# A change to a kernel

A Trainium2 kernel in raw Bass. Each change is traced through the code before it is run; then its result is given, and at the end why.

## The inputs

From the reference program:

~~~python
D_MODEL = 1024
BATCH = 1
SEQ = 256
DEPTH = 1
CONV_WIDTH = 512
CONV_K = 3
N_HEADS = 8
HEAD_DIM = 64
V_DIM = 2 * HEAD_DIM
ATTN_QK = N_HEADS * 2 * HEAD_DIM
ATTN_V = N_HEADS * V_DIM
Q_BLOCK = 128
N_BUCKETS = 32
MAX_DISTANCE = 128
N_EXPERTS = 32
TOP_K = 4
D_EXPERT = D_MODEL
SWIGLU_ALPHA = 1.702
SWIGLU_LIMIT = 7.0
MOE_BLOCK = 256
D_IN = 3 * CONV_WIDTH + 2 * ATTN_QK + ATTN_V + 2 * D_MODEL
EPS = 1e-6
kernel_name = "hybrid_conv_diffattn_moe_adaln_block"
_drawn_inputs = setup_inputs
def setup_inputs(seed: int = 0) -> dict:
    key = jax.random.key(seed)
    ks = jax.random.split(key, 32)
    f32 = jnp.float32
    L = DEPTH
    def nrm(k, shape, scale):
        return jax.random.normal(k, shape, f32) * scale
    return {
        'x': nrm(ks[0], (BATCH, SEQ, D_MODEL), 1.0),
        'c': nrm(ks[1], (BATCH, D_MODEL), 1.0),
        'w_ada': nrm(ks[2], (L, D_MODEL, 6 * D_MODEL), 0.5 * D_MODEL ** -0.5),
        'b_ada': nrm(ks[3], (L, 6 * D_MODEL), 0.02),
        'norm1_g': 1.0 + nrm(ks[4], (L, D_MODEL), 0.02),
        'norm2_g': 1.0 + nrm(ks[5], (L, D_MODEL), 0.02),
        'w_in': nrm(ks[6], (L, D_MODEL, D_IN), D_MODEL ** -0.5),
        'conv_w': nrm(ks[7], (L, CONV_K, CONV_WIDTH), CONV_K ** -0.5),
        'conv_b': nrm(ks[8], (L, CONV_WIDTH), 0.02),
        'w_out_conv': nrm(ks[9], (L, CONV_WIDTH, D_MODEL), CONV_WIDTH ** -0.5),
        'lambda_q1': nrm(ks[10], (L, HEAD_DIM), 0.1),
        'lambda_k1': nrm(ks[11], (L, HEAD_DIM), 0.1),
        'lambda_q2': nrm(ks[12], (L, HEAD_DIM), 0.1),
        'lambda_k2': nrm(ks[13], (L, HEAD_DIM), 0.1),
        'subln_g': 1.0 + nrm(ks[14], (L, V_DIM), 0.02),
        'w_o_attn': nrm(ks[15], (L, ATTN_V, D_MODEL), ATTN_V ** -0.5),
        'w_merge': nrm(ks[16], (L, D_MODEL, D_MODEL), D_MODEL ** -0.5),
        'w_router': nrm(ks[17], (L, D_MODEL, N_EXPERTS), D_MODEL ** -0.5),
        'b_router': nrm(ks[18], (L, N_EXPERTS), 0.01),
        'w_gate_up': nrm(ks[19], (L, N_EXPERTS, D_MODEL, 2 * D_EXPERT), D_MODEL ** -0.5),
        'b_gate_up': nrm(ks[20], (L, N_EXPERTS, 2 * D_EXPERT), 0.02),
        'w_down': nrm(ks[21], (L, N_EXPERTS, D_EXPERT, D_MODEL), D_EXPERT ** -0.5),
        'b_down': nrm(ks[22], (L, N_EXPERTS, D_MODEL), 0.02),
        'rel_bias_table': nrm(ks[23], (N_BUCKETS, N_HEADS), 0.5),
        'normf_g': 1.0 + nrm(ks[24], (D_MODEL,), 0.02),
    }
def setup_inputs(seed=0):
    import zlib
    import numpy as np
    out = dict(_drawn_inputs(seed))
    spreads = {}
    factors = {'norm1_g': 4.313,
     'norm2_g': 27.712,
     'conv_b': 57.152,
     'lambda_q1': 200.0,
     'lambda_q2': 200.0,
     'subln_g': 179.748,
     'b_router': 56.64,
     'b_gate_up': 64.0,
     'b_down': 200.0,
     'normf_g': 24.77,
     'lambda_k2': 6.813,
     'rel_bias_table': 7.046}
    for name, (base, spread) in spreads.items():
        noise = np.random.default_rng([zlib.crc32(name.encode()), seed]).standard_normal(out[name].shape)
        drawn = base * np.exp(spread * noise) if base else spread * noise
        out[name] = __import__('jax').numpy.asarray(drawn.astype(out[name].dtype))
    for name, factor in factors.items():
        out[name] = (out[name] * factor).astype(out[name].dtype)
    return out
~~~

## The kernel

This version passes the check below. Parts that the changes do not touch are left out, as marked.

~~~python
import math
from contextlib import ExitStack
import numpy as np
import concourse.bass as bass
from concourse import mybir
F32 = mybir.dt.float32
F32R = mybir.dt.float32r
I32 = mybir.dt.int32
ALU = mybir.AluOpType
ACT = mybir.ActivationFunctionType
AX = mybir.AxisListType.X
P = 128
D = 1024
S = 256
KD = D // P
T = S // P
CONV = 512
KC = CONV // P
H = 8
HD = 64
VD = 2 * HD
NB = 32
MAX_DISTANCE = 128
E = 32
TOPK = 4
F = 1024
CAP = 64
# ... lines 28 to 30 left out
LAM_INIT = 0.8 - 0.6 * math.exp(-0.3 * 0)
MASKED = -3.0e38
TAKEN = 3.0e38
SLOT = 2048
# ... lines 35 to 37 left out
ROUNDS = -(-S // CAP)
CATCH_UP = 8
# ... lines 40 to 49 stand in the diff
             GA0: 4608, GA1: 5120, GB0: 5632, GB1: 6144}
CHUNKS = [(p, j) for j in range(2) for p in (Q0, K0, V0)]
# ... lines 52 to 54 left out
ADA_FROM = 3
STREAM = [("w", n) for n in range(ADA_FROM)]
# ... lines 57 to 61 left out
STAGE, WIDE, WIDE_UNTIL = 3, 5, 16
BUFFER, BEFORE, USES = {}, {}, {}
# ... lines 64 to 66 left out
for _n in range(len(STREAM)):
    _wide = _wide and not (STREAM[_n][0] == "w" and STREAM[_n][1] > WIDE_UNTIL)
    _b = min(range(WIDE if _wide else STAGE), key=lambda b: _last.get(b, -1))
    BEFORE[_n] = _last.get(_b)
# ... lines 71 to 77 stand in the diff
         13: [("att", 6)], 14: [("att", 7)], 15: [("att", 8)], 16: [("att", 9)], 17: [("att", 10)],
         19: [("modt", 0)], 20: [("modt", 1)], 21: [("modt", 2)], 22: [("modt", 3)]}
# ... lines 80 to 83 left out
        self.eng, self.sem, self.n, self.base = eng, sem, 0, None
    def value(self):
        return self.n if self.base is None else self.base + self.n
    def done(self, ins):
        self.n += 1
        return ins.then_inc(self.sem, 1)
    def wait(self):
        self.eng.wait_ge(self.sem, self.value())
def dap(ap, offset, dims):
    return bass.AP(tensor=ap.tensor, offset=ap.offset + offset, ap=dims)
# ... lines 94 to 98 left out
def block_kernel(nc, x, c, w_ada, b_ada, norm1_g, norm2_g, w_in, conv_w, conv_b, w_out_conv,
# ... lines 100 to 102 left out
    with ExitStack() as ctx:
# ... lines 104 to 112 left out
        def sem(name):
            return ctx.enter_context(nc.semaphore(name))
        x_sb = sb("x_sb", T * D)[:, :].rearrange("p (t n) -> p t n", t=T)
# ... lines 116 to 127 left out
        r_work = sb("r_work", 2756)
        r_cu = sb("r_cu", 1544)
        cst = sb("cst", NCONST)
# ... lines 131 to 138 left out
        stage = [at(f"stage{n}", o, SLOT) for n, o in enumerate([*o_stage, o_gate, o_gate + 8192])]
        w_hi = [at(f"w_hi{n}", o_w[2 * n], SLOT, F32R)[:, :].rearrange("p (k n) -> p k n", k=4) for n in range(2)]
        w_lo = [at(f"w_lo{n}", o_w[2 * n + 1], SLOT, F32R)[:, :].rearrange("p (k n) -> p k n", k=4) for n in range(2)]
        x_hi = at("x_hi", o_hh, 2048, F32R)[:, :].rearrange("p (k n) -> p k n", k=KD)
        x_lo = at("x_lo", o_hl, 2048, F32R)[:, :].rearrange("p (k n) -> p k n", k=KD)
# ... lines 144 to 148 left out
        r_bada = at("r_bada", o_bp, 2048)
        ada_first = [at(f"ada_first{n}", o, SLOT)
                     for n, o in enumerate([o_oh, o_ol, o_k, o_gb, o_bias, o_oh, o_ol, o_k])]
# ... lines 152 to 154 left out
        xn = r_xn[:, :].rearrange("p (t n) -> p t n", t=T)
        hT = r_ht[:, :].rearrange("p (k n) -> p k n", k=KD)
# ... lines 157 to 166 left out
        bias_t = r_bias[:, :].rearrange("p (h n) -> p h n", h=H)
# ... lines 168 to 174 stand in the diff
        hot = r_conv[0:NB, 128:512]
        g_sb = r_conv[0:H, 512:896]
        rows = r_conv[0:NVEC, 896:1024]
        cs32 = r_cu[:, 1288:1544].rearrange("p (k n) -> p k n", k=KD)
        lam_rows = r_conv[0:1, 1280:1536].rearrange("p (a n) -> p a n", a=4)
        table = r_conv[0:NB, 1536:1544]
        lam_s = r_conv[0:1, 1544:1552]
        csig = r_conv[:, 1552:1560]
# ... lines 183 to 196 left out
        aT = r_work[:, 2240:2752].rearrange("p (c n) -> p c n", c=4)
        ident = cst[:, C_ID:C_ID + 128]
        tri = cst[:, C_TRI:C_TRI + 128]
# ... lines 200 to 205 stand in the diff
            used_small[0] += n
            assert used_small[0] <= NSMALL
            return small[:, used_small[0] - n:used_small[0]]
        vecT = piece(NVEC)
        modT = piece(48)
        a1 = piece(KD)
        a2 = piece(KD)
        wr = piece(KD * E).rearrange("p (k n) -> p k n", k=KD)
        wra = piece(KD * E).rearrange("p (k n) -> p k n", k=KD)
        wsh = piece(E)
        brb = piece(E)
        stat = piece(8)
# ... lines 218 to 221 left out
        nlam = piece(1)
# ... lines 223 to 241 left out
        ps = ctx.enter_context(nc.psum_tensor("ps", [P, 8, 512], F32))
        scratch = nc.dram_tensor("bias_rows", (H, 384), F32, kind="Internal").ap()
        first_landed = [sem(f"first{n}_landed") for n in range(KD)]
        stage_landed = [sem(f"stage{n}_landed") for n in range(WIDE)]
        slot_landed = [sem(f"slot{n}_landed") for n in range(NSLOT + TWICE)]
        ada_used, up_used, down_used = sem("ada_used"), sem("up_used"), sem("down_used")
        x_landed, rows_landed, ada_b_landed = sem("x_landed"), sem("rows_landed"), sem("ada_b_landed")
        ada_rest_landed = sem("ada_rest_landed")
        bada_cleared = sem("bada_cleared")
        bias_in, bias_out, bias_back = sem("bias_in"), sem("bias_out"), sem("bias_back")
        wr_landed, late_landed, nf_landed = sem("wr_landed"), sem("late_landed"), sem("nf_landed")
        vec_turned, vec_ready = sem("vec_turned"), sem("vec_ready")
        c_ready, lam_landed, lam_exp, lam_ready, lam_out = (sem("c_ready"), sem("lam_landed"), sem("lam_exp"),
                                                          sem("lam_ready"), sem("lam_out"))
        csig_ready = sem("csig_ready")
        g_made, g_ready, bias_whole = sem("g_made"), sem("g_ready"), sem("bias_whole")
        sumsq, xn_ready, x_turned = sem("sumsq"), sem("xn_ready"), sem("x_turned")
        xT_act, xT_dve = sem("xT_act"), sem("xT_dve")
        mod_ready, mod_turned, modT_ready = sem("mod_ready"), sem("mod_turned"), sem("modT_ready")
        gate_rows, gates_ready, a1_ready = sem("gate_rows"), sem("gates_ready"), sem("a1_ready")
        half_done, hi_ready, lo_ready = sem("half_done"), sem("hi_ready"), sem("lo_ready")
        h_hi_ready, h_lo_ready, conv_hi, conv_lo = sem("h_hi_ready"), sem("h_lo_ready"), sem("conv_hi"), sem("conv_lo")
# ... lines 264 to 291 left out
        r_x_ready, r_o_ready, r_x1_ready, r_fin_ready = (
            sem("r_x_ready"), sem("r_o_ready"), sem("r_x1_ready"), sem("r_fin_ready"))
        dve_step, act_step, pool_step = sem("dve_step"), sem("act_step"), sem("pool_step")
        def slot(j, parity):
            return NSLOT + j if j < TWICE and parity else j
# ... lines 297 to 303 stand in the diff
        def wait_front_used(eng, what):
            if what[0] == "ada":
                eng.wait_ge(ada_used, KD * what[1] + what[2] + 1)
            else:
                eng.wait_ge(lo_ready, what[1] + 1)
        def wait_product(eng, p, h):
            eng.wait_ge(half_done, 2 * LAST_CHUNK[p] + h + 1)
        def panel_bank(p, h):
            return 2 * p + h if p in (Q0, K0, V0) else h
        def wait_evacuated(eng, p, h):
            eng.wait_ge(bank_free[h], p + 1)
# ... lines 315 to 325 stand in the diff
                w = {OC0: w_out_conv, OC1: w_out_conv, WO0: w_o_attn, WO1: w_o_attn, MG0: w_merge, MG1: w_merge}[p]
                w, col = w[0].rearrange("(k p) n -> p k n", p=P), 512 * (p in (OC1, WO1, MG1))
            return w[:, 4 * j:4 * j + 4, col:col + 512]
        block = ctx.enter_context(nc.Block())
        @block.sync
        def _(sp):
            def load_slot(j, e, parity):
                n = slot(j, parity)
                if j < UP_SLOTS:
                    sp.dma_start(expert[n][:, :], w_gate_up[0, e, P * j:P * j + P, :]).then_inc(slot_landed[n], 16)
                else:
                    d = (j - UP_SLOTS) * 2 * P
                    src = w_down[0, e, d:d + 2 * P, :].rearrange("(k p) n -> p k n", p=P)
                    sp.dma_start(expert[n][:, :].rearrange("p (k n) -> p k n", k=2), src).then_inc(slot_landed[n], 16)
# ... lines 340 to 380 stand in the diff
                    sp.wait_ge(conv_lo, 1)
                elif early == 4:
                    wait_product(sp, OC1, 1)
                elif early == 5:
                    wait_evacuated(sp, OC1, 1)
# ... lines 386 to 427 left out
        def _(pool):
            own = Steps(pool, pool_step)
            def root(dst, src, n, t=0):
                w = slice(t, t + src.shape[1])
                own.done(nc.gpsimd.tensor_scalar(padded[:, w], src, 1.0 / n, EPS, ALU.mult, ALU.add))
                own.wait()
                return nc.gpsimd.tensor_tensor(dst, padded[:, w], minus_half[:, w], ALU.pow)
            def root_of_halves(t):
                own.done(nc.gpsimd.tensor_tensor(stat[:, 4 + t:5 + t], stat[:, 4 + t:5 + t], stat[:, 6 + t:7 + t],
# ... lines 437 to 443 stand in the diff
            pool.wait_ge(bias_back, 16)
            nc.gpsimd.affine_select(out=bias_t, in_=bias_t, compare_op=ALU.is_ge, fill=MASKED, base=2 * P - 1,
                                    pattern=[[0, H], [-1, S]], channel_multiplier=-1).then_inc(bias_whole, 1)
# ... lines 447 to 460 left out
            for t in range(T):
                nc.gpsimd.tensor_copy(acc[:, t, :], x_sb[:, t, :]).then_inc(acc_started, 1)
# ... lines 463 to 465 left out
        @block.tensor
# ... lines 467 to 521 stand in the diff
                elif p in (WO0, WO1):
                    hi, lo = o_hi, o_lo
                    pe.wait_ge(oT_ready, H)
                else:
                    hi, lo = x_hi, x_lo
                    pe.wait_ge(m_lo, 2 * j + 2)
                pe.wait_ge(lo_ready, n + 1)
                wh, wl = w_hi[n % 2], w_lo[n % 2]
# ... lines 530 to 544 stand in the diff
                                 for k in range(4) for x_part, w_part in ((hi, wh), (hi, wl), (lo, wh))]
                        groups = [parts]
                    else:
                        groups = []
                        for blk in range(2):
                            col = (2 * h + blk) * P
                            groups.append([(ps[:, bank, blk * S:blk * S + S], w_part[:, k, col:col + P],
                                            x_part[:, 4 * j + k, :])
                                           for k in range(4) for w_part, x_part in ((wh, hi), (wh, lo), (wl, hi))])
                    for group in groups:
                        for i, (out_ap, lhs, rhs) in enumerate(group):
# ... lines 556 to 561 stand in the diff
                    half = n // 4
                    for p in (Q0, K0) if half == 0 else (Q1, K1):
# ... lines 564 to 594 left out
                if 3 <= n <= H + 2:
# ... lines 596 to 599 left out
                    for t in range(T):
                        mm = pe.transpose(ps[:, 7, t * P:t * P + P], o_n[:, t, :], ident)
# ... lines 602 to 616 stand in the diff
                    r = 32 * (g + half)
                    mm = pe.matmul(ps[:, 6 + half, :], ones[r:r + 1, :], mod[b][r:r + 1, :], start=True, stop=True)
# ... lines 619 to 635 left out
            for n in range(len(CHUNKS)):
# ... lines 637 to 646 stand in the diff
                    else:
                        mod_step(step)
                if n == ROUTER_BIAS:
                    pe.wait_ge(wra_ready, 1)
                    pe.wait_ge(gates_ready, 2)
                    pe.matmul(ps[:, 7, 0:E], ones, wsh, start=True, stop=True).then_inc(bias_r_done, 1)
# ... lines 653 to 770 left out
        def _(act):
# ... lines 772 to 779 left out
            for t in range(T):
                act.wait_ge(x_landed, 16 * T)
                act.activation(xn[:, t, :], x_sb[:, t, :], ACT.Square, accum_out=stat[:, t:t + 1]).then_inc(sumsq, 1)
            act.wait_ge(vec_ready, 1)
# ... lines 784 to 800 stand in the diff
            def split(n):
                wait_chunk(act, ("w", n))
                if n >= 2:
                    act.wait_ge(half_done, 2 * (n - 2) + 2)
                src = front_chunk(STREAM.index(("w", n)))[0][:, :].rearrange("p (k n) -> p k n", k=4)
                act.activation(w_hi[n % 2], src, ACT.Copy).then_inc(hi_ready, 1)
# ... lines 807 to 831 left out
            def attention(n):
# ... lines 833 to 845 left out
                if 2 <= n <= H + 1:
                    act.wait_ge(pv_done, n - 1)
                    for t in range(T):
                        ins = own.done(act.activation(junk[:, 0:P], ps[:, 5, t * P:t * P + P], ACT.Square,
                                                      accum_out=oss[:, t:t + 1]))
                        own.wait()
                    act.activation(junk[:, P:P + 1], junk[:, 0:1], ACT.Copy).then_inc(osq_done, 1)
                if 3 <= n <= H + 2:
                    act.wait_ge(o_turned, n - 2)
# ... lines 855 to 875 stand in the diff
                    act.dma_start(bias_t, dap(scratch, 0, [[1, P], [384, H], [1, S]])).then_inc(bias_back, 16)
                for kind, step in AFTER.get(n, []):
# ... lines 878 to 931 left out
            for n, (half, t, bank) in enumerate(LAST_PARTS):
# ... lines 933 to 935 left out
                act.activation(junk2, acc[:, t, 512 * half:512 * half + 512], ACT.Square,
                               accum_out=stat[:, 4 + 2 * half + t:5 + 2 * half + t]).then_inc(fin_sumsq, 1)
        @block.vector
        def _(v):
            own = Steps(v, dve_step)
            def normalise(dst, src, r):
# ... lines 942 to 1003 stand in the diff
                src = front_chunk(STREAM.index(("w", n)))[0][:, :].rearrange("p (k n) -> p k n", k=4)
                v.tensor_tensor(w_lo[n % 2], src, w_hi[n % 2], ALU.subtract).then_inc(lo_ready, 1)
            def attention(n, between):
# ... lines 1007 to 1028 left out
                if n < H:
# ... lines 1030 to 1045 left out
                    ins.then_inc(attn_ready, 1)
                if 2 <= n <= H + 1:
# ... lines 1048 to 1050 left out
                    for t in range(T):
                        ins = normalise(o_n[:, t, :], ps[:, 5, t * P:t * P + P], ors[:, t:t + 1])
# ... lines 1053 to 1065 stand in the diff
                v.wait_ge(wr_landed, 32)
                own.done(v.tensor_tensor(wra, wr, modT[:, M_SH2:M_SH2 + KD].unsqueeze(2).broadcast_to([P, KD, E]),
                                         ALU.mult))
                own.wait()
                own.done(v.tensor_reduce(wsh, wra.rearrange("p k n -> p n k"), AX, ALU.add))
                own.wait()
# ... lines 1072 to 1105 left out
            def merged_lo(q):
                v.wait_ge(m_hi, q + 1)
                v.tensor_tensor(x_lo[:, 2 * q:2 * q + 2, :], mT[:, 2 * q:2 * q + 2, :], x_hi[:, 2 * q:2 * q + 2, :],
                                ALU.subtract).then_inc(m_lo, 1)
            def residual(half, t):
# ... lines 1111 to 1113 left out
                wait_product(v, p, t)
# ... lines 1115 to 1135 stand in the diff
                        conv_u(h)
                    elif p in (OC0, OC1):
# ... lines 1138 to 1140 left out
                    elif p == MG0:
                        residual(0, h)
# ... lines 1143 to 1152 stand in the diff
                if ends and p in (WO0, WO1):
# ... lines 1154 to 1333 left out
def constants():
    cst = np.zeros((P, NDRAM), np.float32)
    cst[:, C_ID:C_ID + P] = np.eye(P)
    cst[:, C_TRI:C_TRI + P] = np.triu(np.ones((P, P)), 1)
    cst[:, C_ONE:C_ONE + P] = 1.0
    cst[:, C_IOTA:C_IOTA + CAP] = 1 + np.arange(CAP)
# ... lines 1340 to 1345 stand in the diff
    return cst, hot
_INS = ["x", "c", "w_ada", "b_ada", "norm1_g", "norm2_g", "w_in", "conv_w", "conv_b", "w_out_conv",
# ... lines 1348 to 1353 left out
    cst, hot = constants()
# ... lines 1355 to 1363 left out
~~~

## The check

Each version is built for the chip and then run in the instruction-level simulator with its race detector on. The run must end, and the outputs must be finite and agree with the reference within bounds. A version can fail by a data race, a semaphore race, a deadlock, NaN or inf, wrong values, a read of memory that it has not written, or a refusal by the build. The simulator fills memory that was never written with NaN and refuses most reads of bytes that still belong to an earlier tile. The race detector takes semaphore waits and drains, with what follows from them, as order. Queue order serves between TensorE's matmuls and transposes, except in the row-tile case below; on another engine it does not order a compute instruction's write after an earlier compute instruction's read, whatever the distance. It also counts as data races, when nothing orders them, two engines on one PSUM bank and 32-partition quadrant, reads included; two matmuls from different row tiles of one tiling mode into one bank and quadrant; and two Pool instructions in which different Q7 cores both read or both write the same 16 partitions, the cores being counted from each operand's start partition. A wait on an engine's compute instruction covers its earlier compute instructions. Most reads of SBUF or PSUM bytes last written under another tensor's name are refused, padding included.

## Change 1, to the kernel above

~~~diff
--- before.py
+++ after.py
@@ -40,10 +40,11 @@
 LAST_PARTS = [(0, 0, 4), (1, 0, 5), (0, 1, 2), (1, 1, 7)]
 V_G1, V_G2, V_CB, V_CW, V_SUB, V_C = 0, 8, 16, 20, 32, 33
 NVEC = 41
+K_OF = [slice(0, 2), slice(2, 4), slice(4, 8)]
 M_SH1, M_SC1, M_SH2, M_SC2 = 0, 8, 24, 32
-C_ID, C_TRI, C_ONE, C_IOTA, C_THR, C_PAIR, C_QUAD = 0, 128, 256, 384, 448, 452, 454
-NCONST = 454
-NDRAM = 454 + 32
+C_ID, C_TRI, C_ONE, C_IOTA, C_THR, C_PAIR, C_FOUR, C_QUAD = 0, 128, 256, 384, 448, 452, 454, 455
+NCONST = 455
+NDRAM = 455 + 32
 NSMALL = 1300
 Q0, K0, V0, Q1, K1, V1, CB, CC, CU, GA0, GA1, GB0, GB1, OC0, OC1, WO0, WO1, MG0, MG1 = range(19)
 PANEL_COL = {CB: 0, CC: 512, CU: 1024, Q0: 1536, Q1: 2048, K0: 2560, K1: 3072, V0: 3584, V1: 4096,
@@ -71,7 +72,7 @@
     _last[_b] = _n
     _uses[_b] += 1
     BUFFER[_n], USES[_n] = _b, _uses[_b]
-BIAS_AFTER = 1
+BIAS_AFTER = 2
 STAGE_ORDER = sorted(range(STAGE), key=lambda b: _last[b])
 STAGE_LAST = [STREAM[_last[b]][1] for b in STAGE_ORDER]
 AFTER = {7: [("att", 0)], 8: [("att", 1)], 9: [("att", 2)], 10: [("att", 3)], 11: [("att", 4)], 12: [("att", 5)],
@@ -168,7 +169,8 @@
         ga = r_gate[:, 0:2048].rearrange("p (k n) -> p k n", k=KD)
         gb = r_gate[:, 2048:4096].rearrange("p (k n) -> p k n", k=KD)
         bada = r_bada[:, :].rearrange("p (b n) -> p b n", b=4)
-        mod = [bada[:, b, :] for b in range(4)]
+        mod_q = [r_work[:, 512 * q:512 * q + 512] for q in range(2)]
+        mod = [*mod_q, *(bada[:, b, :] for b in range(1, 4))]
         bT = r_conv[:, 0:1024].rearrange("p (k n) -> p k n", k=KC)
         cT = r_conv[:, 1024:2048].rearrange("p (k n) -> p k n", k=KC)
         cu = r_cu[:, 0:1032].rearrange("p (k n) -> p k n", k=KC)
@@ -200,6 +202,7 @@
         ones = cst[:, C_ONE:C_ONE + 128]
         iota = cst[:, C_IOTA:C_IOTA + CAP]
         pair_sum = cst[:, C_PAIR:C_PAIR + 2]
+        four_sum = cst[:, C_FOUR:C_FOUR + 1]
         thr = cst[:, C_THR:C_THR + ROUNDS - 1]
         used_small = [0]
         def piece(n):
@@ -297,7 +300,8 @@
         def wait_slot(eng, j, m, parity):
             eng.wait_ge(slot_landed[slot(j, parity)], 16 * m + 16 if j < TWICE else 16 * (2 * m + parity) + 16)
         def front_chunk(n):
-            return stage[BUFFER[n]], stage_landed[BUFFER[n]], 16 * USES[n]
+            halves = BUFFER[n] in (BUFFER[0], BUFFER[1])
+            return stage[BUFFER[n]], stage_landed[BUFFER[n]], 16 * USES[n] + 16 * halves
         def wait_chunk(eng, what):
             _, landed, value = front_chunk(STREAM.index(what))
             eng.wait_ge(landed, value)
@@ -315,11 +319,14 @@
         win = w_in[0].rearrange("(k p) n -> p k n", p=P)
         x_dram = x[0].rearrange("(t p) n -> t p n", p=P)
         out_dram = out[0].rearrange("(t p) n -> t p n", p=P)
-        def front_source(what):
+        def front_source(what, half=0):
             if what[0] == "ada":
                 _, b, k = what
                 return w_ada[0, P * k:P * k + P, SLOT * b:SLOT * b + SLOT]
             p, j = CHUNKS[what[1]]
+            if what[1] < 2:
+                first = win[:, 2 * what[1] + half, PANEL_COL[Q0]:PANEL_COL[Q0] + 512]
+                return dap(first, 0, [list(first.ap[0]), [PANEL_COL[K0] - PANEL_COL[Q0], 2], [1, 512]])
             if p in PANEL_COL:
                 w, col = win, PANEL_COL[p]
             else:
@@ -340,41 +347,62 @@
             for t in range(T):
                 sp.dma_start(x_sb[:, t, :], x_dram[t]).then_inc(x_landed, 16)
             sp.dma_start(cst[:, :], consts[:, 0:NCONST]).then_inc(rows_landed, 16)
-            def ada_half(half):
+            def ada_quarter(q):
+                for c in range(2):
+                    n = 2 * q + c
+                    for j in range(4):
+                        row = P * (4 * c + j)
+                        src = w_ada[0, row:row + P, 0:SLOT].rearrange("p (g q n) -> p g q n", g=2, q=4)[:, :, q, :]
+                        dst = ada_first[n][:, 512 * j:512 * j + 512].rearrange("p (g n) -> p g n", g=2)
+                        sp.dma_start(dst, src).then_inc(first_landed[n], 16)
+                    if n == 0:
+                        sp.wait_ge(bada_cleared, 2)
+                        for qq in range(2):
+                            sp.dma_start(mod_q[qq][0:1, :].rearrange("p (g n) -> p g n", g=2),
+                                         dap(b_ada, 256 * qq, [[0, 1], [1024, 2], [1, 256]])).then_inc(ada_b_landed, 16)
+                    if n == 1:
+                        for i, v in enumerate((lambda_q1, lambda_k1, lambda_q2, lambda_k2)):
+                            sp.dma_start(lam_rows[:, i, :], v).then_inc(lam_landed, 16)
+            def ada_half():
                 for c in range(4):
-                    n = 4 * half + c
+                    n = 4 + c
                     if n >= 5:
                         sp.wait_ge(ada_used, n - 4)
                     for j in range(2):
                         row = P * (2 * c + j)
-                        src = w_ada[0, row:row + P, 0:SLOT].rearrange("p (g h n) -> p g h n", g=2, h=2)[:, :, half, :]
+                        src = w_ada[0, row:row + P, 0:SLOT].rearrange("p (g h n) -> p g h n", g=2, h=2)[:, :, 1, :]
                         dst = ada_first[n][:, 1024 * j:1024 * j + 1024].rearrange("p (g n) -> p g n", g=2)
                         sp.dma_start(dst, src).then_inc(first_landed[n], 16)
-                    if n == 0:
-                        for i, v in enumerate((lambda_q1, lambda_k1, lambda_q2, lambda_k2)):
-                            sp.dma_start(lam_rows[:, i, :], v).then_inc(lam_landed, 16)
-                        sp.dma_start(table, rel_bias_table).then_inc(bias_in, 16)
-                        sp.dma_start(hot, buckets).then_inc(bias_in, 16)
-                    if n == 1:
-                        sp.wait_ge(bada_cleared, 1)
+                    if n == 4:
                         for g in range(2):
-                            sp.dma_start(bada[32 * g:32 * g + 32, 0:2, :],
-                                         dap(b_ada, 1024 * g, [[0, 32], [512, 2], [1, 512]])).then_inc(ada_b_landed, 16)
-            ada_half(0)
+                            sp.dma_start(bada[32 * g:32 * g + 1, 1, :],
+                                         dap(b_ada, 1024 * g + 512, [[0, 1], [1, 512]])).then_inc(ada_b_landed, 16)
+            ada_quarter(0)
             for n, what in enumerate(STREAM):
+                if what == ("w", 1):
+                    ada_quarter(1)
+                    sp.dma_start(table, rel_bias_table).then_inc(bias_in, 16)
+                    sp.dma_start(hot, buckets).then_inc(bias_in, 16)
                 if what == ("w", 3):
-                    ada_half(1)
+                    ada_half()
                 buf, landed, _ = front_chunk(n)
                 if BEFORE[n] is not None:
                     wait_front_used(sp, STREAM[BEFORE[n]])
-                dst = buf[:, :] if what[0] == "ada" else buf[:, :].rearrange("p (k n) -> p k n", k=4)
-                sp.dma_start(dst, front_source(what)).then_inc(landed, 16)
+                if what[0] == "ada":
+                    dst = buf[:, :]
+                elif what[1] < 2:
+                    dst = buf[:, 1024:2048].rearrange("p (q n) -> p q n", q=2)
+                    sp.dma_start(buf[:, 0:1024].rearrange("p (q n) -> p q n", q=2),
+                                 front_source(what)).then_inc(landed, 16)
+                else:
+                    dst = buf[:, :].rearrange("p (k n) -> p k n", k=4)
+                sp.dma_start(dst, front_source(what, 1)).then_inc(landed, 16)
                 early = EARLY.get(what[1]) if what[0] == "w" else None
                 if early == 0:
                     sp.wait_ge(x_turned, 1)
                 elif early == 1:
-                    sp.wait_ge(h_hi_ready, 2)
-                    sp.wait_ge(h_lo_ready, 2)
+                    sp.wait_ge(h_hi_ready, 4)
+                    sp.wait_ge(h_lo_ready, 3)
                 elif early == 2:
                     sp.wait_ge(scores_read, H)
                 elif early == 3:
@@ -437,7 +465,8 @@
                                                  ALU.add))
                 own.wait()
                 return root(stat[:, 2 + t:3 + t], stat[:, 4 + t:5 + t], D, t)
-            nc.gpsimd.memset(r_bada[:, 0:1024], 0.0).then_inc(bada_cleared, 1)
+            nc.gpsimd.memset(r_work[:, 0:1024], 0.0).then_inc(bada_cleared, 1)
+            nc.gpsimd.memset(r_bada[:, 512:2048], 0.0).then_inc(bada_cleared, 1)
             own.done(nc.gpsimd.memset(minus_half, -0.5))
             pool.wait_ge(sumsq, 2)
             root(stat[:, 2:4], stat[:, 0:2], D).then_inc(r_x_ready, 1)
@@ -467,55 +496,96 @@
         def _(pe):
             pe.wait_ge(rows_landed, 16 * 7)
             pe.transpose(ps[:, 7, 0:NVEC], rows, ident[0:NVEC, 0:NVEC]).then_inc(vec_turned, 1)
-            pe.wait_ge(bias_in, 32)
-            pe.matmul(ps[0:H, 6, 0:384], table, hot, start=True, stop=True).then_inc(g_made, 1)
-            for t in range(T):
-                pe.wait_ge(xn_ready, t + 1)
-                for k in range(KD):
-                    m = pe.transpose(ps[:, 2 + k // 2, (k % 2) * S + t * P:(k % 2) * S + t * P + P],
-                                     xn[:, t, k * P:k * P + P], ident)
-            m.then_inc(x_turned, 1)
-            pe.wait_ge(lam_out, 1)
-            pe.wait_ge(vec_ready, 1)
-            pe.matmul(ps[:, 7, 0:1], ones[0:1, :], lam_s[:, 4:5], start=True, stop=True).then_inc(lam_ready, 1)
+            def turn_x():
+                for t in range(T):
+                    pe.wait_ge(xn_ready, t + 1)
+                    for k in range(KD):
+                        m = pe.transpose(ps[:, 2 + k // 2, (k % 2) * S + t * P:(k % 2) * S + t * P + P],
+                                         xn[:, t, k * P:k * P + P], ident)
+                m.then_inc(x_turned, 1)
+            def bias_rows():
+                pe.wait_ge(bias_in, 32)
+                pe.wait_ge(modT_ready, 2)
+                pe.matmul(ps[0:H, 7, 128:512], table, hot, start=True, stop=True).then_inc(g_made, 1)
+            def lam_column():
+                pe.wait_ge(lam_out, 1)
+                pe.matmul(ps[:, 7, 16:17], ones[0:1, :], lam_s[:, 4:5], start=True, stop=True).then_inc(lam_ready, 1)
             def ada_chunk(b, k):
                 if k == 0:
-                    pe.wait_ge(mod_ready, b + 1)
+                    pe.wait_ge(mod_ready, b + 2)
                 wait_chunk(pe, ("ada", b, k))
                 buf = front_chunk(STREAM.index(("ada", b, k)))[0]
                 for g in range(4):
                     m = pe.matmul(ps[32 * g:32 * g + 32, 6, :], cs32[:, k, :], buf[:, 512 * g:512 * g + 512],
                                   start=(k == 0), stop=(k == KD - 1))
                 m.then_inc(ada_used, 1)
-            def ada_first_chunk(half, c):
-                if c == 0 and half == 0:
+            def ada_quarter_chunk(q, c):
+                if c == 0 and q == 0:
                     pe.wait_ge(c_ready, 1)
-                    pe.wait_ge(g_ready, 1)
                 elif c == 0:
                     pe.wait_ge(mod_ready, 1)
-                pe.wait_ge(first_landed[4 * half + c], 32)
+                pe.wait_ge(first_landed[2 * q + c], 64)
+                for r in range(4):
+                    m = pe.matmul(ps[32 * r:32 * r + 32, 6, :], cs32[:, 4 * c + r, :],
+                                  ada_first[2 * q + c][:, 512 * r:512 * r + 512], start=(c == 0), stop=(c == 1))
+                m.then_inc(ada_used, 1)
+            def ada_half_chunk(c):
+                if c == 0:
+                    pe.wait_ge(mod_ready, 2)
+                pe.wait_ge(first_landed[4 + c], 32)
                 for r in range(4):
                     m = pe.matmul(ps[32 * r:32 * r + 32, 6, :], cs32[:, 2 * c + r // 2, :],
-                                  ada_first[4 * half + c][:, 512 * r:512 * r + 512], start=(c == 0), stop=(c == 3))
+                                  ada_first[4 + c][:, 512 * r:512 * r + 512], start=(c == 0), stop=(c == 3))
                 m.then_inc(ada_used, 1)
             def mod_turn(b):
                 for j in range(4):
                     row = mod[b][:, j * P:j * P + P]
                     if b < 2:
+                        m = pe.matmul(ps[:, 7, j:j + 1], row, four_sum, start=True, stop=True)
+                    elif b == 2:
                         m = pe.matmul(ps[:, 7, 2 * j:2 * j + 2], row, pair_sum, start=True, stop=True)
                     else:
                         m = pe.transpose(ps[:, 7, j * P:j * P + P], row, ident)
                 m.then_inc(mod_turned, 1)
-            for c in range(4):
-                ada_first_chunk(0, c)
+            ada_quarter_chunk(0, 0)
+            turn_x()
+            ada_quarter_chunk(0, 1)
+            pe.wait_ge(vec_ready, 1)
             pe.wait_ge(mod_ready, 1)
-            pe.wait_ge(lam_ready, 2)
             mod_turn(0)
+            def product_pass(n, step):
+                if step == 0:
+                    pe.wait_ge(h_hi_ready, (1, 2, 2, 4)[n])
+                    pe.wait_ge(hi_ready, n + 1)
+                    if n < 2:
+                        pe.wait_ge(xT_act, 2)
+                        pe.wait_ge(xT_dve, 2)
+                elif step == 1:
+                    pe.wait_ge(h_lo_ready, min(n, 2) + 1)
+                else:
+                    pe.wait_ge(lo_ready, n + 1)
+                w_part = (w_hi, w_hi, w_lo)[step][n % 2]
+                x_part = (x_hi, x_lo, x_hi)[step]
+                for q in range(2):
+                    for blk in range(2 if n == 3 else 4):
+                        for k in range(4 if n == 3 else 2):
+                            if n == 3:
+                                bank, side, col = q, blk, (2 * q + blk) * P
+                                w_slice, x_slice = w_part[:, k, col:col + P], x_part[:, 4 + k, :]
+                            else:
+                                bank, side, col = 2 * q + blk // 2, blk % 2, blk * P
+                                w_slice, x_slice = w_part[:, 2 * k + q, col:col + P], x_part[:, 2 * n + k, :]
+                            m = pe.matmul(ps[:, bank, side * S:side * S + S], w_slice, x_slice,
+                                          start=(n == 0 and step == 0 and side == 0 and k == 0),
+                                          stop=(n == 3 and step == 2 and side == 1 and k == 3),
+                                          skip_group_check=True)
+                    if step == 2:
+                        m.then_inc(half_done, 1)
             def product(n):
                 p, j = CHUNKS[n]
                 if p in PANEL_COL:
                     hi, lo = x_hi, x_lo
-                    pe.wait_ge(h_lo_ready, 1 if n < 3 else 2)
+                    pe.wait_ge(h_lo_ready, 2 if n < 3 else 3)
                 elif p in (OC0, OC1):
                     hi, lo = b_hi, b_lo
                     pe.wait_ge(conv_lo, 1)
@@ -530,15 +600,13 @@
                 ends = n == LAST_CHUNK[p]
                 for h in range(2):
                     bank = panel_bank(p, h)
-                    if n in (1, 2):
+                    if n == 2:
                         pe.wait_ge(xT_act, 2)
                         pe.wait_ge(xT_dve, 2)
                     elif j == 0 and p > Q0:
                         wait_evacuated(pe, Q0 if p == Q1 else p - 1, h)
                     if n == 2 and h == 1:
-                        pe.wait_ge(mod_ready, 2)
-                        pe.wait_ge(modT_ready, 1)
-                        mod_turn(1)
+                        ada_half_chunk(3)
                     if p in (V0, V1, MG0, MG1):
                         toks = slice(h * P, h * P + P)
                         parts = [(ps[:, bank, :], x_part[:, 4 * j + k, toks], w_part[:, k, :])
@@ -556,6 +624,10 @@
                             first = group is groups[0] and j == 0 and i == 0
                             last = group is groups[-1] and ends and i == len(group) - 1
                             m = pe.matmul(out_ap, lhs, rhs, start=first, stop=last, skip_group_check=True)
+                            if n == 2 and h == 1 and i == 5:
+                                pe.wait_ge(mod_ready, 3)
+                                pe.wait_ge(lam_ready, 2)
+                                mod_turn(2)
                     m.then_inc(half_done, 1)
             def attention(n):
                 if n < H:
@@ -602,15 +674,15 @@
                     mm.then_inc(o_turned, 1)
             def mod_step(n):
                 if n < 2:
-                    pe.wait_ge(mod_ready, n + 3)
+                    pe.wait_ge(mod_ready, n + 4)
                     pe.wait_ge(oT_ready, H)
-                    pe.wait_ge(modT_ready, n + 2)
-                    mod_turn(n + 2)
+                    pe.wait_ge(modT_ready, n + 3)
+                    mod_turn(n + 3)
                     return
-                b, g = (2, 0) if n == 2 else (3, 2)
-                pe.wait_ge(mod_ready, 4)
+                b, g = (3, 0) if n == 2 else (4, 2)
+                pe.wait_ge(mod_ready, 5)
                 if n == 2:
-                    pe.wait_ge(modT_ready, 4)
+                    pe.wait_ge(modT_ready, 5)
                 else:
                     pe.wait_ge(gates_ready, 1)
                 for half in range(2):
@@ -637,10 +709,25 @@
                 what = STREAM.index(("w", n)) + 1
                 if what < len(STREAM) and STREAM[what][0] == "ada":
                     ada_chunk(*STREAM[what][1:])
-                if n in (1, 2):
-                    ada_first_chunk(1, 2 * n - 2)
-                    ada_first_chunk(1, 2 * n - 1)
-                product(n)
+                if n == 2:
+                    bias_rows()
+                    lam_column()
+                    for c in range(3):
+                        ada_half_chunk(c)
+                if n == 0:
+                    product_pass(0, 0)
+                    ada_quarter_chunk(1, 0)
+                    ada_quarter_chunk(1, 1)
+                    product_pass(0, 1)
+                    pe.wait_ge(mod_ready, 2)
+                    pe.wait_ge(modT_ready, 1)
+                    mod_turn(1)
+                    product_pass(0, 2)
+                elif n in (1, 3):
+                    for step in range(3):
+                        product_pass(n, step)
+                else:
+                    product(n)
                 for kind, step in AFTER.get(n, []):
                     if kind == "att":
                         attention(step)
@@ -784,17 +871,15 @@
             act.activation(csig, vecT[:, V_C:V_C + KD], ACT.Sigmoid).then_inc(csig_ready, 1)
             act.wait_ge(lam_exp, 1)
             act.activation(lam_s[:, 2:4], lam_s[:, 0:2], ACT.Exp).then_inc(lam_exp, 1)
-            act.wait_ge(g_ready, 1)
-            act.dma_start(scratch, g_sb).then_inc(bias_out, 16)
             act.wait_ge(x_turned, 1)
             for b in (1, 3):
                 act.activation(hT[:, 2 * b:2 * b + 2, :], ps[:, 2 + b, :].rearrange("p (k n) -> p k n", k=2),
                                ACT.Copy).then_inc(xT_act, 1)
-            def h_parts(half):
-                act.wait_ge(a1_ready, half + 1)
+            def h_parts():
+                act.wait_ge(a1_ready, 3)
                 act.wait_ge(xT_act, 2)
                 act.wait_ge(xT_dve, 2)
-                for k in range(4 * half, 4 * half + 4):
+                for k in (6, 7):
                     ins = act.activation(x_hi[:, k, :], hT[:, k, :], ACT.Identity, scale=a1[:, k:k + 1],
                                          bias=modT[:, M_SH1 + k:M_SH1 + k + 1])
                 ins.then_inc(h_hi_ready, 1)
@@ -855,21 +940,26 @@
                     act.activation(o_hi[:, n - 3, :].rearrange("p (t n) -> p t n", t=T), backward(ps[:, 7, 0:S], T),
                                    ACT.Copy, scale=sub[:, 0:1]).then_inc(oT_hi, 1)
             split(0)
-            h_parts(0)
             split(1)
-            for g in range(4):
-                act.dma_start(bada[32 * g:32 * g + 32, 2:4, :],
-                              dap(b_ada, SLOT + 512 * g, [[0, 32], [SLOT, 2], [1, 512]])).then_inc(ada_rest_landed, 16)
-            act.dma_start(wr, w_router[0].rearrange("(k p) n -> p k n", p=P)).then_inc(wr_landed, 16)
-            act.dma_start(brb, dap(b_router, 0, [[0, P], [1, E]])).then_inc(wr_landed, 16)
             for n, (p, j) in enumerate(CHUNKS):
+                if n == 1:
+                    act.wait_ge(g_ready, 1)
+                    act.dma_start(scratch, g_sb).then_inc(bias_out, 16)
                 if n == LAST_CHUNK[p]:
                     for h in range(2):
                         evacuate(p, h)
                 if n + 2 < len(CHUNKS):
                     split(n + 2)
                 if n == 1:
-                    h_parts(1)
+                    h_parts()
+                if n == 3:
+                    for g in range(4):
+                        act.dma_start(bada[32 * g:32 * g + 1, 2:4, :],
+                                      dap(b_ada, SLOT + 512 * g,
+                                          [[0, 1], [SLOT, 2], [1, 512]])).then_inc(ada_rest_landed, 16)
+                if n == 5:
+                    act.dma_start(wr, w_router[0].rearrange("(k p) n -> p k n", p=P)).then_inc(wr_landed, 16)
+                    act.dma_start(brb, dap(b_router, 0, [[0, P], [1, E]])).then_inc(wr_landed, 16)
                 if n == BIAS_AFTER:
                     act.wait_ge(bias_out, 16)
                     act.wait_ge(ada_used, 5)
@@ -942,62 +1032,70 @@
                 return v.tensor_scalar(dst, src, r, None, ALU.mult)
             v.wait_ge(vec_turned, 1)
             v.tensor_copy(vecT, ps[:, 7, 0:NVEC]).then_inc(vec_ready, 1)
+            v.wait_ge(csig_ready, 1)
+            own.done(v.tensor_tensor(csig, csig, vecT[:, V_C:V_C + KD], ALU.mult))
+            own.wait()
+            v.tensor_copy(cs32, csig.unsqueeze(2).broadcast_to([P, KD, 32])).then_inc(c_ready, 1)
+            v.wait_ge(r_x_ready, 1)
+            for t in range(T):
+                normalise(xn[:, t, :], x_sb[:, t, :], stat[:, 2 + t:3 + t]).then_inc(xn_ready, 1)
             v.wait_ge(lam_landed, 64)
             lam = lam_rows.rearrange("p (a b) n -> p a b n", b=2)
             own.done(v.tensor_tensor(lam[:, :, 0, :], lam[:, :, 0, :], lam[:, :, 1, :], ALU.mult))
             own.wait()
             v.tensor_reduce(lam_s[:, 0:2], lam[:, :, 0, :], AX, ALU.add).then_inc(lam_exp, 1)
-            v.wait_ge(g_made, 1)
-            v.tensor_copy(g_sb, ps[0:H, 6, 0:384]).then_inc(g_ready, 1)
-            v.wait_ge(csig_ready, 1)
-            own.done(v.tensor_tensor(csig, csig, vecT[:, V_C:V_C + KD], ALU.mult))
-            own.wait()
-            v.tensor_copy(cs32, csig.unsqueeze(2).broadcast_to([P, KD, 32])).then_inc(c_ready, 1)
-            v.wait_ge(r_x_ready, 1)
-            for t in range(T):
-                normalise(xn[:, t, :], x_sb[:, t, :], stat[:, 2 + t:3 + t]).then_inc(xn_ready, 1)
-            v.wait_ge(lam_exp, 2)
-            own.done(v.tensor_tensor(lam_s[:, 4:5], lam_s[:, 3:4], lam_s[:, 2:3], ALU.subtract))
-            own.wait()
-            v.tensor_scalar(lam_s[:, 4:5], lam_s[:, 4:5], -LAM_INIT, None, ALU.add).then_inc(lam_out, 1)
-            v.wait_ge(lam_ready, 1)
-            v.tensor_copy(nlam, ps[:, 7, 0:1]).then_inc(lam_ready, 1)
             v.tensor_scalar(sub, vecT[:, V_SUB:V_SUB + 1], 1.0 - LAM_INIT, None, ALU.mult)
             v.wait_ge(x_turned, 1)
             for b in (0, 2):
                 v.tensor_copy(hT[:, 2 * b:2 * b + 2, :],
                               ps[:, 2 + b, :].rearrange("p (k n) -> p k n", k=2)).then_inc(xT_dve, 1)
+            v.wait_ge(lam_exp, 2)
+            own.done(v.tensor_tensor(lam_s[:, 4:5], lam_s[:, 3:4], lam_s[:, 2:3], ALU.subtract))
+            own.wait()
+            v.tensor_scalar(lam_s[:, 4:5], lam_s[:, 4:5], -LAM_INIT, None, ALU.add).then_inc(lam_out, 1)
+            def bias_and_lam():
+                v.wait_ge(g_made, 1)
+                v.wait_ge(lam_ready, 1)
+                v.tensor_copy(g_sb, ps[0:H, 7, 128:512]).then_inc(g_ready, 1)
+                v.tensor_copy(nlam, ps[:, 7, 16:17]).then_inc(lam_ready, 1)
             def mod_rows(b):
-                v.wait_ge(ada_used, 4 * (b + 1) if b < 2 else KD * b)
-                v.wait_ge(ada_b_landed, 32)
-                if b >= 2:
+                v.wait_ge(ada_used, (2, 4, KD, 2 * KD, 3 * KD)[b])
+                v.wait_ge(ada_b_landed, 32 if b < 2 else 64)
+                if b >= 3:
                     v.wait_ge(ada_rest_landed, 64)
-                v.tensor_tensor(mod[b], ps[:, 6, :], bada[:, b, :], ALU.add).then_inc(mod_ready, 1)
+                v.tensor_tensor(mod[b], ps[:, 6, :], mod[b], ALU.add).then_inc(mod_ready, 1)
             def mod_cols(b):
                 v.wait_ge(mod_turned, b + 1)
                 if b < 2:
-                    dst = modT[:, 0:16].rearrange("p (g h j) -> p g h j", g=2, h=2)[:, :, b, :]
+                    dst = modT[:, 0:16].rearrange("p (g q j) -> p g q j", g=2, q=4)[:, :, b, :]
+                    src = ps[:, 7, 0:4].rearrange("p (g j) -> p g j", g=2)
+                elif b == 2:
+                    dst = modT[:, 0:16].rearrange("p (g h j) -> p g h j", g=2, h=2)[:, :, 1, :]
                     src = ps[:, 7, 0:8].rearrange("p (j g) -> p g j", g=2)
                 else:
-                    dst = modT[:, 16 * (b - 1):16 * b].rearrange("p (g j) -> p g j", g=4)
+                    dst = modT[:, 16 * (b - 2):16 * (b - 1)].rearrange("p (g j) -> p g j", g=4)
                     src = ps[:, 7, :].rearrange("p (j g r) -> p g j r", j=4, r=32)[:, :, :, 0]
                 v.tensor_copy(dst, src).then_inc(modT_ready, 1)
-            def scale1(half):
-                v.wait_ge(modT_ready, half + 1)
-                ks = slice(4 * half, 4 * half + 4)
-                v.scalar_tensor_tensor(out=a1[:, ks], in0=modT[:, M_SC1 + 4 * half:M_SC1 + 4 * half + 4], scalar=1.0,
-                                       in1=vecT[:, V_G1 + 4 * half:V_G1 + 4 * half + 4],
+            def scale1(b):
+                v.wait_ge(modT_ready, b + 1)
+                ks = K_OF[b]
+                v.scalar_tensor_tensor(out=a1[:, ks], in0=modT[:, M_SC1 + ks.start:M_SC1 + ks.stop], scalar=1.0,
+                                       in1=vecT[:, V_G1 + ks.start:V_G1 + ks.stop],
                                        op0=ALU.add, op1=ALU.mult).then_inc(a1_ready, 1)
-                v.wait_ge(a1_ready, half + 1)
-            def h_parts(half):
+                v.wait_ge(a1_ready, b + 1)
+            def h_parts(b):
+                ks = K_OF[b]
                 v.wait_ge(xT_act, 2)
                 v.wait_ge(xT_dve, 2)
-                for k in range(4 * half, 4 * half + 4):
+                for k in range(ks.start, ks.start + 2):
+                    ins = v.tensor_scalar(x_hi[:, k, :], hT[:, k, :], a1[:, k:k + 1],
+                                          modT[:, M_SH1 + k:M_SH1 + k + 1], ALU.mult, ALU.add)
+                ins.then_inc(h_hi_ready, 1)
+                for k in range(ks.start, ks.stop):
                     own.done(v.tensor_scalar(h_sb[:, k, :], hT[:, k, :], a1[:, k:k + 1],
                                              modT[:, M_SH1 + k:M_SH1 + k + 1], ALU.mult, ALU.add))
                 own.wait()
-                v.wait_ge(h_hi_ready, half + 1)
-                ks = slice(4 * half, 4 * half + 4)
+                v.wait_ge(h_hi_ready, b + 1 if b < 2 else 4)
                 v.tensor_tensor(x_lo[:, ks, :], h_sb[:, ks, :], x_hi[:, ks, :], ALU.subtract).then_inc(h_lo_ready, 1)
             def split(n):
                 v.wait_ge(hi_ready, n + 1)
@@ -1053,13 +1151,13 @@
                     ins.then_inc(o_ready, 1)
             def mod_step(n):
                 if n < 2:
-                    mod_cols(n + 2)
+                    mod_cols(n + 3)
                     return
                 v.wait_ge(gate_rows, n - 1)
                 v.tensor_copy((g1b if n == 2 else g2b).rearrange("p (b n) -> p b n", b=2),
                               ps[:, 6:8, :]).then_inc(gates_ready, 1)
             def router_weights():
-                v.wait_ge(modT_ready, 4)
+                v.wait_ge(modT_ready, 5)
                 own.done(v.scalar_tensor_tensor(out=a2, in0=modT[:, M_SC2:M_SC2 + KD], scalar=1.0,
                                                 in1=vecT[:, V_G2:V_G2 + KD], op0=ALU.add, op1=ALU.mult))
                 own.wait()
@@ -1115,21 +1213,25 @@
                 v.tensor_tensor(tmp, ps[:, t, :], g1b[:, cols], ALU.mult).then_inc(bank_free[t], 1)
                 wait_evacuated(v, p, t)
                 v.tensor_tensor(x_sb[:, t, cols], x_sb[:, t, cols], tmp, ALU.add).then_inc(x1_ready, 1)
-            mod_rows(0)
-            mod_cols(0)
-            scale1(0)
-            split(0)
-            h_parts(0)
-            split(1)
+            for b in range(2):
+                mod_rows(b)
+                mod_cols(b)
+                scale1(b)
+                h_parts(b)
+                split(b)
             for n, (p, j) in enumerate(CHUNKS):
                 if n == 1:
-                    mod_rows(1)
+                    bias_and_lam()
+                    mod_rows(2)
+                    mod_cols(2)
+                    scale1(2)
+                    h_parts(2)
                 def split_next():
                     if n + 2 < len(CHUNKS):
                         split(n + 2)
                 what = STREAM.index(("w", n))
                 if STREAM[what + 1:what + 2] and STREAM[what + 1][0] == "ada" and STREAM[what + 1][2] == KD - 1:
-                    mod_rows(STREAM[what + 1][1] + 1)
+                    mod_rows(STREAM[what + 1][1] + 2)
                 ends = n == LAST_CHUNK[p]
                 for h in range(2 if ends else 0):
                     if p == CU:
@@ -1143,10 +1245,6 @@
                 steps = AFTER.get(n, [])
                 if not steps or steps[0][0] != "att":
                     split_next()
-                if n == 1:
-                    mod_cols(1)
-                    scale1(1)
-                    h_parts(1)
                 if n == CONV_LO:
                     v.wait_ge(conv_hi, 1)
                     v.tensor_tensor(b_lo, bT, b_hi, ALU.subtract).then_inc(conv_lo, 1)
@@ -1340,6 +1438,7 @@
     cst[:, C_THR:C_THR + ROUNDS - 1] = CAP * np.arange(1, ROUNDS)
     for g in range(2):
         cst[[32 * g, 64 + 32 * g], C_PAIR + g] = 1.0
+    cst[[0, 32, 64, 96], C_FOUR] = 1.0
     cst[np.arange(P), C_QUAD + np.arange(P) % 32] = 1.0
     dist = np.maximum(S - 1 - np.arange(384), 0)
     hot = (distance_bucket(dist)[None, :] == np.arange(NB)[:, None]).astype(np.float32)
~~~

### Trace

1. The hunks, in order.
- `K_OF`, `C_FOUR`: one more constant column, so cst is 455 wide.
- `BIAS_AFTER` moves from 1 to 2.
- `mod` grows to five: two tiles in `r_work[:, 0:1024]`, then `bada` 1 to 3.
- `front_chunk`/`front_source`: w0 and w1 become two DMAs each, carrying Q0 and K0 for k 0..3. `stage_landed` gains 16.
- SP: `ada_quarter(0)`, `ada_quarter(1)`, `ada_half`. `first_landed`, `ada_b_landed`, `bias_in` and `lam_landed` are touched.
- Pool: two memsets, `bada_cleared` 2.
- PE: quarter chunks in bank 6; turns, bias rows and lambda in bank 7; `product_pass` in banks 0 to 3.
- ACT: `h_parts` only k 6, 7; DMAs moved.
- DVE: `mod_rows`/`mod_cols`/`scale1`/`h_parts` for b 0..2, `bias_and_lam`.
- constants: four ones in `C_FOUR`.

2. Quarter arithmetic. Chunk c, slot r holds weight row block 4c+r, and `cs32[:, 4 * c + r, :]` matches. Bank 6 holds four partial sums on partition groups 32r. `four_sum` has ones at 0, 32, 64, 96, so their sum is whole. The b_ada row goes only to partition 0 of a cleared tile, so it is added once. Columns 0:256 are shift and 256:512 are scale. Turn j gives ps 0:4 as (g j), stored at `[:, :, b, :]` with q=4: k 0,1 then k 2,3. `K_OF` agrees. For b=2, r = 2j+g, `pair_sum` adds 32g and 64+32g, and bias lies on 32g only. The values are right.

3. w0 and w1. The half h DMA writes two 512-column pieces (Q0, K0) for k = 2n+h, so piece 2h+q. `w_part[:, 2 * k + q, ...]` with `x_part[:, 2 * n + k, :]` matches. In each of banks 0 to 3 start is set at side 0, k 0 of pass 0; side 1 then meets clear bits and overwrites, as the Trainium skill's PSUM page says. Chunk 3 adds Q0's k 4..7 in banks 0 and 1; `product(4)` adds K0's in banks 2 and 3. Stage waits: first use 16+16 = 32, second 48, equal to all increments issued by then on buffers 0 and 1. Sound.

4. Can the engines lock? PE: quarter (0,0), turn_x, quarter (0,1), then mod_ready 1 from DVE with ada_used 2. Pass (0,0) needs h_hi_ready 1 and hi_ready 1. Quarter 1 brings ada_used to 4; DVE reaches `mod_rows(1)` after `split(0)`, which needs only hi_ready 1. PE's mod_turn(1) precedes pass (0,2), and DVE's `mod_cols(1)` needs that turn: no cycle. At n=2 PE issues `bias_rows`, `lam_column` and half chunks 0..2; DVE at n=1 waits g_made and lam_ready 1, then ada_used 8. The eighth comes at h==1, before the inner wait for mod_ready 3. ACT at n=1 waits g_ready, then half_done 4 for split(3), then a1_ready 3. All progress.

5. Bank 7. vec_ready precedes mod_turn(0); modT_ready 1 precedes mod_turn(1); modT_ready 2 precedes the bias rows; `lam_ready, 2`, incremented by the last of the two DVE copies, precedes mod_turn(2). Bank 6 goes by mod_ready 1, 2, then 3 for the next chunks. No pairing collides.

6. Reuse of `ada_first`. Chunk 5 goes over chunk 0's bytes after ada_used 1, chunk 6 after 2, chunk 7 after 3. bias_t goes over chunk 4's bytes after ada_used 5, which is half chunk 0. `h_hi_ready` counts 3 and 4 come from DVE and ACT, but ACT's follows a1_ready 3, after counts 1 and 2, and no wait names 3. Closed.

7. Next, `ada_b_landed`. `ada_quarter(0)` issues two DMAs into `mod_q[0]` and `mod_q[1]`, 32 in total. `ada_half` at n == 4 issues two more into `bada[32 * g:32 * g + 1, 1, :]` on the same semaphore, 64 in total. DVE waits `v.wait_ge(ada_b_landed, 32 if b < 2 else 64)`. Does anything stop the later two before the 32 has been observed?

8. SP's path between them: the rest of quarter 0, w0 (BEFORE None), then quarter 1, whose body has no wait at n 2 and 3, table, hot, w1, w2, then `ada_half`, called before w3. At n == 4 the guard `if n >= 5` is skipped, so the two bias DMAs go out with no wait. The first five stream entries take fresh buffers, so BEFORE holds nothing there. EARLY is left out; its first case waits only `x_turned`, which PE signals after turn_x, independent of the b_ada DMAs. Its second waits h_hi_ready 4, which needs the half's weights and so cannot stand ahead of them.

9. So all four DMAs can be in flight together. The DMA page of the Trainium skill says completion is not FIFO per issuing engine, and warns that two DMAs in flight sharing one semaphore let a wait pass early; the same queue does not help. The 32 can be met by mod_q[0]'s 16 and a later bada row's 16, without mod_q[1]'s, or by two bada rows' alone. Then `mod_rows(0)` and `mod_rows(1)` pass a wait for 32 that names no definite two of the four DMAs. `mod_rows(0)`'s other wait, ada_used 2, follows `first_landed` 0 and 1 only, and counts no increment of `ada_b_landed`. In the old code the total was 32, so every wait took the full count; this one no longer does.

10. The remaining places. `ada_rest_landed` 64 is a full count. ACT's rest rows come after its a1_ready 3, which follows bada_cleared 2 through SP's issue and DVE's wait for 64. `wr_landed` and `bias_in` keep full counts. Other users of `r_work[:, 0:1024]` stand partly in left-out lines; no verdict rests on them.

11. Weighing: values, cycles and banks trace cleanly. The one fault is the partial wait of 32 on a semaphore whose later increments from `ada_half` are unordered with it. It holds from the structure of the code whichever DMA lands first. The forecast is a semaphore race on `ada_b_landed`.

Verdict before the run: it fails with a semaphore race (chance of passing: 12 in 100).

### Result

The version failed with a semaphore race.

~~~text
SemaphoreRace: DVE (I-3898) waits for semaphore $136 ada_b_landed >= 32, which can be met by SP (I-116) (incremented it to 16), SP (I-117) (incremented it to 32) and also by SP (I-143) (incremented it to 48), SP (I-144) (incremented it to 64): on hardware the wait may pass after either.
~~~

## Trying a fix

Step 9 found this fault: I-116 and I-117 are the DMAs into `mod_q`, bringing `ada_b_landed` to 16 and 32. I-143 and I-144 are those of `ada_half` into `bada`, bringing it to 48 and 64. I-3898 is the wait for 32 in `mod_rows`.

~~~diff
--- before.py
+++ after.py
@@ -377,5 +377,5 @@
                         for g in range(2):
                             sp.dma_start(bada[32 * g:32 * g + 1, 1, :],
-                                         dap(b_ada, 1024 * g + 512, [[0, 1], [1, 512]])).then_inc(ada_b_landed, 16)
+                                         dap(b_ada, 1024 * g + 512, [[0, 1], [1, 512]])).then_inc(first_landed[4], 16)
             ada_quarter(0)
             for n, what in enumerate(STREAM):
@@ -533,5 +533,5 @@
                 if c == 0:
                     pe.wait_ge(mod_ready, 2)
-                pe.wait_ge(first_landed[4 + c], 32)
+                pe.wait_ge(first_landed[4 + c], 64 if c == 0 else 32)
                 for r in range(4):
                     m = pe.matmul(ps[32 * r:32 * r + 32, 6, :], cs32[:, 2 * c + r // 2, :],
@@ -1061,5 +1061,7 @@
             def mod_rows(b):
                 v.wait_ge(ada_used, (2, 4, KD, 2 * KD, 3 * KD)[b])
-                v.wait_ge(ada_b_landed, 32 if b < 2 else 64)
+                v.wait_ge(ada_b_landed, 32)
+                if b >= 2:
+                    v.wait_ge(first_landed[4], 64)
                 if b >= 3:
                     v.wait_ge(ada_rest_landed, 64)
~~~

`ada_b_landed` now totals 32, a full count. `first_landed[4]` totals 64 from two weight DMAs and two bias rows; PE and DVE both take the full count. All four are issued before either engine needs them, so no cycle arises, and no semaphore is added. The remaining risk is a second fault hidden by the first, most likely over `r_work[:, 0:1024]`, whose other users are partly unprinted. Chance of passing: 77 in 100.

The patched version passed the check.

The pass confirms that the printed lines no longer race on `ada_b_landed`; the patched version was not run on a chip. The patch cures the fault: 32 and 64 are now the full totals. It adds one order that the values do not need: half chunk 0 on PE now waits for two bias rows it does not read. DVE's new wait for 64 repeats what `ada_used` 8 already implies. No run tested the hunks separately.

## Why change 1 failed

The rule that decides the case is in the message and on the DMA page of the Trainium skill: DMAs in flight together on one semaphore may complete in any order, so a partial count names no particular transfer. The kernel before the change issued two DMAs on this semaphore, total 32, so its wait took the full count.

The page records stale reads from two in-flight DMAs on one semaphore in one test program; this kernel was not run on a chip.

The trace in hindsight. The forecast was right, by the real cause. Steps 7 to 9 decided it. Recounted: stage counts 32 and 48, `ada_used` 5 as half chunk 0, old total 32 and new total 64 all agree. Step 8 leaned partly on the left-out contents of STREAM and EARLY; the message settles that nothing there orders the later increments behind the wait. Step 10 left other users of `r_work[:, 0:1024]` open; the patched version, which keeps that layout, settles it for the check only.

To carry over. When a change adds DMAs to a semaphore that already has a wait, compare that wait's count with the new total: a wait below it is safe only if the later DMAs are issued after the wait has been passed, or after the DMAs it counts have landed.
